# A change to a kernel

A Trainium2 kernel in raw Bass. Each change is traced through the code before it is run; then its result is given, and at the end why.

## The inputs

From the reference program:

~~~python
D_MODEL = 2048
BATCH = 1
SEQ = 256
DEPTH = 2
GRID_W = 64
A_HEAD_DIM = 128
A_WIDTH = D_MODEL // 2
A_HEADS = A_WIDTH // A_HEAD_DIM
HGRN_CHUNK = 64
B_WIDTH = D_MODEL // 2
B_GROUP_DIM = 128
B_GROUPS = B_WIDTH // B_GROUP_DIM
B_CHUNK = 128
IN0_COLS = 5 * A_WIDTH + 2 * B_WIDTH
MIX0_WIDTH = A_WIDTH + B_WIDTH
C_HEAD_DIM = 128
C_Q_HEADS = D_MODEL // C_HEAD_DIM
C_KV_HEADS = C_Q_HEADS // 4
C_GROUP = C_Q_HEADS // C_KV_HEADS
C_Q_BLOCK = 128
ROPE_THETA = 10000.0
IN1_COLS = (C_Q_HEADS + 2 * C_KV_HEADS) * C_HEAD_DIM
MIX1_WIDTH = C_Q_HEADS * C_HEAD_DIM
D_FF = 5632
CONV_W = 3
N_EVEN = (DEPTH + 1) // 2
N_ODD = DEPTH // 2
ALPHA = (2.0 * DEPTH) ** 0.25
BETA = (8.0 * DEPTH) ** -0.25
LN_EPS = 1e-5
RMS_EPS = 1e-6
DEPTH_2 = 1
D_RNN = 2048
RNN_BLOCKS = 16
RNN_BLOCK_W = D_RNN // RNN_BLOCKS
CONV_W_2 = 4
LRU_C = 8.0
HEAD_DIM = 128
HEADS_PER_GROUP = 8
DILATED_GROUPS = ((128, 1), (512, 4), (2048, 16))
N_GROUPS = len(DILATED_GROUPS)
ATTN_BLOCK = 128
def setup_inputs(seed=0):
    out = dict(first_inputs(seed))
    for name, value in second_inputs(seed + 1).items():
        if name != "x":
            out[name + "_2"] = value
    return out
def setup_inputs(seed=0):
    import zlib
    import numpy as np
    out = dict(_drawn_inputs(seed))
    spreads = {}
    factors = {'hgrn_lb_table': 4.589,
     'hgrn_norm_g': 8.0,
     'gmlp_ln_g': 8.0,
     'gmlp_ln_b': 8.0,
     'gmlp_bias': 8.0,
     'q_norm_g': 8.0,
     'k_norm_g': 8.0,
     'ffn_conv_b': 3.836,
     'b_rg_2': 8.0,
     'b_ig_2': 8.0,
     'ln_post_g_2': 3.938}
    for name, (base, spread) in spreads.items():
        noise = np.random.default_rng([zlib.crc32(name.encode()), seed]).standard_normal(out[name].shape)
        drawn = base * np.exp(spread * noise) if base else spread * noise
        out[name] = __import__('jax').numpy.asarray(drawn.astype(out[name].dtype))
    for name, factor in factors.items():
        out[name] = (out[name] * factor).astype(out[name].dtype)
    return out
~~~

## The kernel

This version passes the check below. Parts that the changes do not touch are left out, as marked.

~~~python
import math
from contextlib import ExitStack
import numpy as np
import concourse.bass as bass
from concourse import mybir
from concourse.alu_op_type import AluOpType as ALU
F32 = mybir.dt.float32
F32R = mybir.dt.float32r
I32 = mybir.dt.int32
ACT = mybir.ActivationFunctionType
AX = mybir.AxisListType.X
P = 128
T = 256
DM = 2048
MT = DM // P
# ... lines 16 to 27 left out
STAGES = [("mix0_in", 14, 4), ("mix0_out", 4, 4),
          ("up0", 2 * FG, 4), ("down0", 4, FT // CK),
          ("attn_in", 6, 4), ("attn_out", 4, 4),
          ("up1", 2 * FG, 4), ("down1", 4, FT // CK),
          ("rnn_in", 8, 4), ("half0", 10, 4), ("half1", 10, 4), ("gates", 8, 4),
          ("dil_out", 4, 2), ("rnn_out", 4, 4), ("last_out", 4, 4)]
TASK0, CHUNK0, NTASK, NCHUNK_OF = {}, {}, {}, {}
_t = _c = 0
for _name, _n, _k in STAGES:
    TASK0[_name], CHUNK0[_name], NTASK[_name], NCHUNK_OF[_name] = _t, _c, _n, _k
    _t += _n
    _c += _n * _k
NCHUNKS = _c
_READY = ["mix0_in", "mix0_out", "up0", "attn_in", "attn_out", "up1", "rnn_in"]
# ... lines 42 to 56 left out
CONS = [("ident", P), ("seg_start", T), ("fw_mask", 4 * P), ("bw_mask", 4 * P),
# ... lines 58 to 65 left out
def program(nc, d):
    ctx = ExitStack()
    with ctx:
# ... lines 69 to 89 left out
        ident = place("ident", [P, P])
# ... lines 91 to 105 left out
        acc = ctx.enter_context(nc.psum_tensor("acc", [P, 8, 2 * T], F32))
# ... lines 107 to 117 left out
        acc_free = sem("acc_free")
# ... lines 119 to 132 left out
        var_ready = sem("var_ready")
        rstd_ready = sem("rstd_ready")
        norm_ready = sem("norm_ready")
        out_ready = [sem("out_ready%d" % q) for q in range(4)]
        out_stored = sem("out_stored")
        block = ctx.enter_context(nc.Block())
        on = [name for name, _, _ in STAGES]
        def col(name, i=0, n=1):
            return par[:, bass.ds(PAR0[name] + i, n)]
        def loop(eng, trips, unroll=False):
            if trips == 1 or unroll:
                yield from range(trips)
            else:
                with eng.Fori(0, trips) as i:
                    yield i
        def cast_chunk(act, n, slot):
            act.wait_ge(raw_landed[slot], 16 * (n // 2 + 1) if isinstance(n, int) else n * 8 + (16 - 8 * slot))
            if not isinstance(n, int) or n >= 2:
                act.wait_ge(chunk_used, n - 1)
            nc.scalar.activation(whi[:, slot, :], raw[:, slot, :], ACT.Copy).then_inc(weights_hi, 1)
        def split_chunk(dve, n, slot):
# ... lines 154 to 160 stand in the diff
                    for c in range(1, nch):
                        at_c = t * nch + c
                        n = CHUNK0[name] + i * (per * nch) + at_c
                        if not isinstance(n, int) or n + 1 < NCHUNKS:
                            piece(eng, n + 1, (at_c + 1) % 2)
                        if between:
                            between(i, t, c)
                        if c == nch - 1:
# ... lines 169 to 178 stand in the diff
                if unroll or hi - lo == 1:
                    yield from range(lo, hi)
                else:
                    with eng.Fori(lo, hi) as i:
                        yield i
        def multiply(pe, name, moving, ready=None, cuts=(), extra=None, banks_read=None):
            per, nch = 2, NCHUNK_OF[name]
            for i in spans(pe, name, cuts):
                for t in range(per):
                    pe.wait_ge(acc_free, TASK0[name] + i * per + t + 1)
                    if banks_read:
                        banks_read(i, t)
                    for c in range(nch):
                        at_c = t * nch + c
                        s = at_c % 2
                        if extra:
                            extra(i, t, c)
                        if t == 0 and ready:
                            ready(pe, c)
                        pe.wait_ge(weights_split, CHUNK0[name] + i * (per * nch) + at_c + 1)
                        for f in range(CF):
                            bank = 4 * t + f
                            for kk in range(CK):
# ... lines 202 to 205 left out
                                if k == 0:
                                    nc.tensor.matmul(*both, start=True, stop=False)
                                    last = nc.tensor.matmul(*rest, start=False, stop=False)
                                else:
                                    nc.tensor.matmul(*rest, start=False, stop=False)
                                    last = nc.tensor.matmul(*both, start=False,
                                                            stop=(k == CK * nch - 1))
                        last.then_inc(chunk_used, 1)
# ... lines 214 to 225 left out
        def dve_store(first_tile):
            def after(i, t, task, n):
                nc.vector.wait_ge(chunk_used, n + 1)
                for f in range(CF):
                    o = read_out(u[:, bass.ds(first_tile + i * 8 + t * 4 + f, 1), :].squeeze(1), 4 * t + f)
                o.then_inc(acc_free, 1)
            return after
        def dve_residual():
            def after(i, t, task, n):
# ... lines 235 to 237 left out
                o.then_inc(acc_free, 1)
# ... lines 239 to 248 left out
        def act_square(occ, m, src):
# ... lines 250 to 252 left out
            else:
                nc.scalar.wait_ge(acc_free, TASK0["last_out"] + m + 3)
            nc.scalar.wait_ge(sq_used, n + 1)
            nc.scalar.activation(esq[:], src[:, 4 * m:4 * m + 4, :], ACT.Square).then_inc(sq_ready, 1)
        def act_between(occ, src):
            def between(i, t, c):
                if c == 2 and i + t:
                    act_square(occ, 2 * i + t - 1, src)
            return between
        def pool_sums(occ, src):
            pool = nc.gpsimd
            if occ == 5:
                pool.wait_ge(acc_free, TASK0["last_out"] + 3)
# ... lines 266 to 345 left out
        def hi_part(act, q, src, dst=None):
            dst = xhl[:, 4 * q:4 * q + 4, :] if dst is None else dst
            nc.scalar.activation(dst[:, :, 0:T], src, ACT.Copy).then_inc(x_hi, 1)
        def dve_norm(occ, nxt):
            dve = nc.vector
            for q in range(4):
# ... lines 352 to 358 left out
                if nxt and q:
                    lo_part(dve, q - 1, z[:, 4 * q - 4:4 * q, :], READY0[nxt] + q)
        def act_affine(occ, g, b, nxt, off, quarters):
            act = nc.scalar
            for q in quarters:
# ... lines 364 to 369 left out
                if nxt:
# ... lines 371 to 376 left out
        def late_act(name, between):
            def run(i, t, c):
                if isinstance(i, int) and (i, t, c) == (0, 0, 1):
                    occ, ln, layer = NORM_BEFORE[name]
                    act_affine(occ, ln + "_g", ln + "_b", name, layer * MT, (3,))
                if between:
                    between(i, t, c)
            return run
        def late_dve(name, between):
            def run(i, t, c):
                if isinstance(i, int) and (i, t, c) == (0, 0, 1):
                    lo_part(nc.vector, 3, z[:, 12:16, :], READY0[name] + 4)
                between(i, t, c)
            return run
# ... lines 391 to 409 left out
        def dve_pad(i, t, task, n):
# ... lines 411 to 413 left out
            o.then_inc(acc_free, 1)
        def dve_conv(layer):
            def between(i, t, c):
# ... lines 417 to 426 left out
                elif not isinstance(i, int) or i > 0:
# ... lines 428 to 434 left out
            return between, value
# ... lines 436 to 466 left out
        hg = {n: sem("hg_" + n) for n in (
            "sig", "gate", "key", "log", "diff", "exp", "klast", "kmid", "ktok_ps", "ktok", "vtok_ps", "vtok",
# ... lines 469 to 473 left out
        def flat(x):
            return x.rearrange("p a n -> p (a n)")
# ... lines 476 to 485 left out
        def hgrn_in_act(i, t, c):
# ... lines 487 to 491 left out
            if c == 1 and 0 <= j < 4:
                act.wait_ge(acc_free, j + 3)
                act.activation(tiles(F0 + 4 * j), tiles(F0 + 4 * j), ACT.Sigmoid).then_inc(hg["sig"], 1)
            if c == 1 and VT0 <= j < VT0 + 2:
                act.wait_ge(acc_free, j + 3)
# ... lines 497 to 499 left out
            if c == 2 and 0 <= task - 3 < 4:
                k = task - 3
                act.wait_ge(hg["ktok_ps"], k + 1)
                for b in range(2):
                    o = act.activation(flat(tiles(L0 + 4 * k + 2 * b, 2)), acc[:, b0 + b, :], ACT.Copy)
# ... lines 505 to 513 left out
            if c == 3 and IT0 <= j < IT0 + 2:
                act.wait_ge(hg["vtok_ps"], j - IT0 + 1)
                for b in range(2):
                    o = act.activation(flat(tiles(4 * j + 2 * b, 2)), acc[:, b0 + 2 + b, :], ACT.Copy)
                o.then_inc(hg["vtok"], 1)
# ... lines 519 to 531 left out
            if c == 3 and task == 9:
                act.wait_ge(gm["tok_ps"], 1)
                for b in range(4):
                    o = act.activation(flat(tiles(V0 + 2 * b, 2)), acc[:, b0 + b, :], ACT.Copy)
                o.then_inc(gm["tok"], 1)
            if c == 1 and GT0 <= j < GT0 + 2:
                act.wait_ge(acc_free, j + 3)
                act.activation(tiles(4 * j), tiles(4 * j), ACT.Silu).then_inc(hg["silu"], 1)
        def hgrn_in_dve(i, t, c):
# ... lines 541 to 585 left out
            if c == 3 and task == 11:
                dve.wait_ge(gm["out_ps"], 1)
                for b in range(4):
                    o = dve.tensor_tensor(flat(tiles(UU0 + 2 * b, 2)), flat(tiles(UU0 + 2 * b, 2)),
# ... lines 590 to 616 left out
        def hgrn_in_pe(i, t, c):
# ... lines 618 to 621 left out
            if 0 <= k < 4 or task == 7 or task == 9 or task == 11 or IT0 <= j < IT0 + 2:
                pe.wait_ge(acc_free, task + 2)
            if 0 <= k < 4:
# ... lines 625 to 627 left out
                for f in range(4):
                    for b in range(2):
                        x = 2 * f + b
                        o = pe.transpose(acc[:, b0 + x // 4, (x % 4) * P:(x % 4 + 1) * P],
                                         u[:, L0 + 4 * k + f, b * P:(b + 1) * P], ident[:])
# ... lines 633 to 635 left out
            if IT0 <= j < IT0 + 2:
                for f in range(4):
                    for b in range(2):
                        x = 2 * f + b
                        o = pe.transpose(acc[:, b0 + 2 + x // 4, (x % 4) * P:(x % 4 + 1) * P],
                                         u[:, 4 * j + f, b * P:(b + 1) * P], ident[:])
                o.then_inc(hg["vtok_ps"], 1)
            if task == 9:
                pe.wait_ge(gm["affine"], 1)
                for x in range(2 * HT):
                    o = pe.transpose(acc[:, b0 + x // 4, (x % 4) * P:(x % 4 + 1) * P],
                                     u[:, V0 + x // 2, (x % 2) * P:(x % 2 + 1) * P], ident[:])
# ... lines 648 to 656 left out
        def hgrn_in_read(i, t):
# ... lines 658 to 660 left out
            if IT0 <= task - 2 < IT0 + 2:
                pe.wait_ge(hg["vtok"], task - 1 - IT0)
# ... lines 663 to 676 left out
        def hgrn_act(act):
            act.wait_ge(acc_free, TASK0["mix0_out"] + 2)
            act.dma_start(flat(bwm[:]), d["con"][:, CON0["bw_mask"]:CON0["bw_mask"] + 4 * P]).then_inc(hg["masks"], 16)
            hgrn_in_act(7, 0, 1)
            for g in range(NG):
                act.wait_ge(hg["qdiff"], g + 1)
                act.activation(qmid[:, g % 2], qmid[:, g % 2], ACT.Exp).then_inc(hg["qexp"], 1)
                for dr, last in enumerate((SEG - 1, 0)):
                    f = tiles(ftile(g, 2 * dr), 2)
                    act.activation(decay[:, ftile(g, 2 * dr):ftile(g, 2 * dr) + 2, :], f[:, :, last:T:SEG], ACT.Exp)
# ... lines 687 to 697 left out
            rn = osq.rearrange("p (b a) n -> p b (a n)", b=4)
            act.activation(rn, acc[:, 4:8, :], ACT.Ln, bias=eps[:, 1:2], scale=1.0 / P)
            act.drain()
            for b in range(2):
                act.activation(osq[:, 4 * b:4 * b + 4, :], osq[:, 4 * b:4 * b + 4, :], ACT.Exp, scale=-0.5)\
                   .then_inc(hg["rn"], 1)
            act.wait_ge(hg["done"], 1)
            hi_part(act, 0, tiles(Q0))
        def hgrn_dve(dve):
            def qdiff(g):
                for dr in range(2):
                    f = tiles(ftile(g, 2 * dr), 2)
                    o = dve.tensor_tensor(segs(qmid[:, g % 2, 2 * dr:2 * dr + 2, :]), segs(f),
                                          seg_point(f, POINTS[dr][0]), ALU.subtract)
                o.then_inc(hg["qdiff"], 1)
            qdiff(0)
            for g in range(NG):
                s, q = g % 2, tiles(Q0 + 2 * g, 2)
                if g + 1 < NG:
                    qdiff(g + 1)
                dve.wait_ge(hg["qexp"], g + 1)
# ... lines 719 to 724 stand in the diff
                    for a in range(4):
                        sg = j if a < 2 else NSEG - 1 - j
                        kv, st = kv_place(a, sg), lambda j: state[:, s, 3 * a + j, :]
                        if j == 0:
                            o = dve.tensor_copy(st(j), kv)
                        else:
                            o = dve.scalar_tensor_tensor(st(j), st(j - 1), decay[:, ftile(g, a), sg:sg + 1], kv,
                                                         ALU.mult, ALU.add)
                    if j < 2:
                        dve.drain()
                o.then_inc(hg["state"], 1)
                if g == 0:
                    dve.wait_ge(hg["masks"], 16)
                    dve.wait_ge(hg["zeroed"], 1)
                dve.wait_ge(hg["score_ps"], g + 1)
                for dr, mask in enumerate((fwm, bwm)):
                    o = dve.copy_predicated(prob[:, s, 4 * dr:4 * dr + 4, :], mask[:].bitcast(I32),
                                            acc[:, 1 + dr, :].rearrange("p (a n) -> p a n", a=4))
                o.then_inc(hg["prob"], 1)
                if g:
                    hgrn_take(dve, g - 1)
            hgrn_take(dve, NG - 1)
            for q in (2, 3):
                lo_part(dve, q, tiles(UU0 - 8 + 4 * q), READY0["mix0_out"] + q - 1)
# ... lines 749 to 757 left out
            lo_part(dve, 0, tiles(Q0), READY0["mix0_out"] + 3)
        def hgrn_take(dve, g):
            dve.wait_ge(hg["qcum"], g + 1)
            dve.wait_ge(hg["out_ps"], g + 1)
            dve.tensor_copy(flat(tiles(Q0 + 2 * g, 2)), acc[:, 7 * (g % 2), :]).then_inc(hg["out"], 1)
        def hgrn_pool(pool):
            hgrn_in_pool(pool)
            pool.wait_ge(chunk_used, CHUNK0["mix0_out"])
# ... lines 766 to 772 left out
        def hgrn_pe(pe):
# ... lines 774 to 790 left out
            pe.wait_ge(acc_free, TASK0["mix0_out"] + 2)
# ... lines 792 to 817 left out
            for b in range(4):
                pe.wait_ge(hg["sq"], b + 1)
                o = nc.tensor.matmul(acc[:, 4 + b, :], ones[:], flat(osq[:, 2 * b:2 * b + 2, :]), start=True, stop=True)
# ... lines 821 to 829 left out
        at_ = {n: sem("at_" + n) for n in (
            "con", "sq", "ms_ps", "rn", "g", "rot_ps", "cos", "rot", "turned", "vtok_ps", "vtok", "score_ps", "max",
            "exp", "prob", "ptok_ps", "ptok", "out_ps", "hi", "lo")}
# ... lines 833 to 837 left out
        def since(i, t, lo, hi):
            j = 2 * i + t - 1 if isinstance(i, int) else i * 2 + (t - 1)
            return j if not isinstance(i, int) or lo <= j < hi else None
        def heads(first, j):
            return u[:, bass.ds(j * 4 + first, 4), :]
        def since(i, t, lo, hi):
            j = 2 * i + t - 1 if isinstance(i, int) else i * 2 + (t - 1)
            return j if not isinstance(i, int) or lo <= j < hi else None
        def flat(x):
            return x.rearrange("p a n -> p (a n)")
        def norm_turn_act(i, t, c):
# ... lines 849 to 851 left out
            if c == 1:
                act.wait_ge(acc_free, TASK0["attn_in"] + j + 3)
# ... lines 854 to 861 left out
        def norm_turn_dve(i, t, c):
# ... lines 863 to 882 left out
        def norm_turn_pe(i, t, c):
# ... lines 884 to 887 left out
            pe.wait_ge(acc_free, TASK0["attn_in"] + j + 3)
            pe.wait_ge(at_["sq"], j + 1)
            for h in range(2):
                o = pe.matmul(acc[:, b0 + h, :], ones[:], flat(r_sq[:, 2 * h:2 * h + 2, :]), start=True, stop=True)
# ... lines 892 to 894 left out
            for h in range(2):
                o = pe.matmul(acc[:, b0 + 2 + h, :], perm1[:], flat(r_g[:, 2 * h:2 * h + 2, :]), start=True, stop=True)
# ... lines 897 to 902 left out
        def attn_act(act):
            act.wait_ge(acc_free, TASK0["attn_out"] + 2)
            act.wait_ge(at_["vtok_ps"], 1)
            for b in range(2):
                o = act.activation(flat(v_tok[:, 4 * b:4 * b + 4, :]), acc[:, 6 + b, :], ACT.Copy)
            o.then_inc(at_["vtok"], 1)
            for n in range(NUNIT + 1):
                if n < NUNIT:
                    s = n % 2
                    act.wait_ge(at_["max"], n + 1)
                    if n >= 2:
                        act.wait_ge(at_["ptok_ps"], n - 1)
# ... lines 915 to 918 left out
                if n:
                    m = n - 1
                    act.wait_ge(at_["ptok_ps"], m + 1)
                    for h in range(2):
                        o = act.activation(p_tok[:, h, :], acc[:, 4 + h, :], ACT.Copy)
                    o.then_inc(at_["ptok"], 1)
                    act.wait_ge(at_["out_ps"], m + 1)
                    act.activation(xhl[:, 2 * m:2 * m + 2, 0:T],
                                   acc[:, 6 + m % 2, :].rearrange("p (h n) -> p h n", h=2), ACT.Copy)\
                       .then_inc(x_hi if m % 2 else at_["hi"], 1)
        def attn_dve(dve):
            for n in range(NUNIT + 2):
                if 1 <= n <= NUNIT:
                    m = n - 1
                    s = m % 2
                    dve.wait_ge(at_["exp"], m + 1)
                    dve.reciprocal(rs[:, s, :], rs[:, s, :])
                    dve.drain()
                    dve.tensor_tensor(p_row[:, s], p_row[:, s], rs[:, s, :].unsqueeze(2).to_broadcast([P, 4, T]),
                                      ALU.mult).then_inc(at_["prob"], 1)
                if n < NUNIT:
                    s = n % 2
                    if n >= 2:
                        dve.drain()
                        dve.wait_ge(at_["exp"], n - 1)
                    dve.wait_ge(at_["score_ps"], n + 1)
                    dve.tensor_reduce(mx[:, s, :], acc[:, 2 * s:2 * s + 2, :].rearrange("p h (b n) -> p (h b) n", b=2),
# ... lines 946 to 951 stand in the diff
                        dve.wait_ge(x_hi, READY0["attn_out"] + m // 2 + 1)
                    else:
                        dve.wait_ge(at_["hi"], m // 2 + 1)
                    dst = xhl[:, 2 * m:2 * m + 2, :]
                    o = dve.tensor_tensor(dst[:, :, T:2 * T], acc[:, 6 + m % 2, :].rearrange("p (h n) -> p h n", h=2),
                                          dst[:, :, 0:T].bitcast(F32), ALU.subtract)
                    o.then_inc(moving_ready if m % 2 else at_["lo"], 1)
        def attn_pool(pool):
            pool.wait_ge(at_["con"], 48)
            for j in loop(pool, NTURN):
                pool.wait_ge(at_["g"], j + 1)
                pool.tensor_tensor(r_cos[:], r_g[:], wide(cos1[:], 4), ALU.mult).then_inc(at_["cos"], 1)
        def attn_pe(pe):
            def scores(n):
                for i in range(4):
                    q = 2 * n + i // 2
                    o = nc.tensor.matmul(acc[:, 2 * (n % 2) + i // 2, (i % 2) * T:(i % 2 + 1) * T],
                                         u[:, q, (i % 2) * P:(i % 2 + 1) * P], u[:, 16 + q // 4, :],
                                         start=True, stop=True)
                o.then_inc(at_["score_ps"], 1)
            pe.wait_ge(acc_free, TASK0["attn_out"] + 1)
# ... lines 973 to 975 left out
            pe.wait_ge(acc_free, TASK0["attn_out"] + 2)
            for g in range(4):
                for b in range(2):
                    o = nc.tensor.transpose(acc[:, 6 + g // 2, (2 * (g % 2) + b) * P:(2 * (g % 2) + b + 1) * P],
                                            u[:, 20 + g, b * P:(b + 1) * P], ident[:])
            o.then_inc(at_["vtok_ps"], 1)
            for n in range(NUNIT):
                pe.wait_ge(at_["prob"], n + 1)
                for i in range(8):
                    h, sb, b = i // 4, i // 2 % 2, i % 2
                    o = nc.tensor.transpose(acc[:, 4 + h, sb * T + b * P:sb * T + (b + 1) * P],
                                            p_row[:, n % 2, 2 * h + b, sb * P:(sb + 1) * P], ident[:])
                o.then_inc(at_["ptok_ps"], 1)
                if n + 2 < NUNIT:
                    scores(n + 2)
                pe.wait_ge(at_["ptok"], n + 1)
                if n == 0:
                    pe.wait_ge(at_["vtok"], 1)
                if n >= 2:
                    if n % 2:
                        pe.wait_ge(moving_ready, READY0["attn_out"] + n // 2)
# ... lines 997 to 1003 left out
            pe.wait_ge(moving_ready, READY0["attn_out"] + 4)
# ... lines 1005 to 1010 left out
        def rnn_act(i, t, c):
# ... lines 1012 to 1045 left out
            if c == 2 and 0 <= q < 4:
                act.wait_ge(acc_free, TASK0["rnn_in"] + 4 + q + 3)
# ... lines 1048 to 1118 left out
        def rnn_pe(i, t, c):
            pe, q = nc.tensor, 2 * i + t - 1
            if c == 3 and 0 <= q < 4:
                if q == 0:
                    pe.wait_ge(ru["con"], 16)
                pe.wait_ge(acc_free, TASK0["rnn_in"] + q + 3)
# ... lines 1125 to 1134 left out
        QD, KD, VD, AG = 2 * MT, 2 * MT + 12, 2 * MT + 24, 2 * MT + 36
# ... lines 1136 to 1141 left out
        (dvt0, dp00, dp10, dt0, dt1, dmx, drs), end = over(
            U0 + 4 * 72 * T, [[P, 6, P], [P, 3 * P], [P, 3 * T], [P, 3, P], [P, 6, P], [P, 2, 2], [P, 2, 2]])
        assert end <= W0
        dvt, dp0, dp1 = (dvt0, dvt1), (dp00, dp01), (dp10, dp11)
        dl = {n: sem("dl_" + n) for n in ("con", "rot_ps", "cos", "rot", "turned", "vtok_ps", "vtok", "score_ps",
                                          "scores_read", "max", "exp", "prob", "ptok_ps", "ptok", "out_ps", "out", "silu", "gated",
                                          "o_done")}
        def dil_act(hf):
            def run(act):
                act.wait_ge(acc_free, TASK0["half%d" % hf] + NTASK["half%d" % hf] + 2)
                for h in range(-1, 4):
                    n, s = h + 4 * hf, h % 2
                    if h >= 0:
                        act.wait_ge(dl["max"], n + 1)
                        act.activation(dp0[s][:], dp0[s][:], ACT.Exp, bias=dmx[:, s, 0:1], accum_out=drs[:, s, 0:1])
                        act.activation(dp1[s][:], dp1[s][:], ACT.Exp, bias=dmx[:, s, 1:2], accum_out=drs[:, s, 1:2])\
                           .then_inc(dl["exp"], 1)
                    if h + 1 < 4:
                        m, r = n + 1, 1 - s
                        act.wait_ge(dl["vtok_ps"], m + 1)
                        act.activation(flat(dvt[r][:])[:, 0:4 * P], acc[:, 3, :], ACT.Copy)
# ... lines 1163 to 1173 stand in the diff
            def run(dve):
                for h in range(-1, 4):
                    n, s = h + 4 * hf, h % 2
                    if h >= 0:
                        dve.wait_ge(dl["exp"], n + 1)
                        dve.reciprocal(drs[:, s, :], drs[:, s, :])
                        dve.drain()
                        dve.tensor_scalar(dp0[s][:], dp0[s][:], drs[:, s, 0:1], None, ALU.mult)
                        dve.tensor_scalar(dp1[s][:], dp1[s][:], drs[:, s, 1:2], None, ALU.mult)\
                           .then_inc(dl["prob"], 1)
                    if h + 1 < 4:
# ... lines 1185 to 1191 stand in the diff
                        dve.scalar_tensor_tensor(dp1[r][:, 2 * T:3 * T], acc[:, 2, 0:T], SCALE,
                                                 mask1[:, 2 * T:3 * T], ALU.mult, ALU.add)\
                           .then_inc(dl["scores_read"], 1)
                        dve.drain()
                        dve.tensor_reduce(dmx[:, r, 0:1], dp0[r][:], AX, ALU.max)
# ... lines 1197 to 1202 stand in the diff
                dve.wait_ge(dl["silu"], hf + 1)
                dve.drain()
                o = u[:, OD + 4 * hf:OD + 4 * hf + 4, :]
                dve.tensor_tensor(o, o, u[:, AG:AG + 4, :], ALU.mult).then_inc(dl["gated"], 1)
            return run
        def dil_pool(hf):
            def run(pool):
                pool.wait_ge(dl["con"], 80)
                def cos(j):
                    pool.wait_ge(acc_free, j + (TASK0["half%d" % hf] + 3))
                    if hf or not isinstance(j, int):
                        pool.wait_ge(dl["turned"], j + 6 * hf)
                    pool.tensor_tensor(t_cos[:], heads(QD, j), wide(cos2[:], 4), ALU.mult).then_inc(dl["cos"], 1)
                cos(0)
                with pool.Fori(1, 6) as j:
                    cos(j)
            return run
        def turn_dve(hf):
            def between(i, t, c):
                dve, j = nc.vector, since(i, t, 0, 6)
                if j is None:
                    return
                if c == 2:
                    dve.drain()
                    dve.wait_ge(dl["rot_ps"], j + 6 * hf + 1)
                    dve.tensor_tensor(t_rot[:], acc[:, 4 * (1 - t):4 * (1 - t) + 2, :].rearrange(
                        "p b (a n) -> p (b a) n", a=2), wide(sin2[:], 4), ALU.mult).then_inc(dl["rot"], 1)
                elif c == 3:
                    dve.drain()
                    dve.wait_ge(dl["cos"], j + 6 * hf + 1)
                    dve.tensor_tensor(heads(QD, j), t_rot[:], t_cos[:], ALU.add).then_inc(dl["turned"], 1)
            return between
        def turn_pe(hf):
            def extra(i, t, c):
                pe, j = nc.tensor, since(i, t, 0, 6)
                if j is None or c != 2:
                    return
                pe.wait_ge(acc_free, j + (TASK0["half%d" % hf] + 3))
                for h in range(2):
                    o = pe.matmul(acc[:, 4 * (1 - t) + h, :], perm2[:],
                                  flat(u[:, bass.ds(j * 4 + (QD + 2 * h), 2), :]), start=True, stop=True)
                o.then_inc(dl["rot_ps"], 1)
            return extra
        def turn_read(hf):
            def banks_read(i, t):
                j = since(i, t, 1, 7)
                if j is not None:
                    nc.tensor.wait_ge(dl["rot"], j + 6 * hf)
# ... lines 1251 to 1268 stand in the diff
                            q, k = u[:, QD + 4 * g + m, :], u[:, KD + 4 * g + m, :]
                            nc.tensor.matmul(acc[:, 0, g * P:(g + 1) * P], q[:, 0:P], k[:, 0:P], start=True, stop=True)
# ... lines 1271 to 1295 stand in the diff
        pre_norm = sem("pre_norm")
        pre_scaled = sem("pre_scaled")
        gates_sig = sem("gates_sig")
        merged = sem("merged")
        fin = sem("fin")
        def pre_act(act):
            act_rstd(5)
            for q in range(4):
                act.wait_ge(pre_norm, q + 1)
                for m in range(4 * q, 4 * q + 4):
                    act.activation(u[:, m, :], u[:, m, :], ACT.Copy, scale=pcol("ln_pre_g_2", m))
                act.drain()
                hi_part(act, q, u[:, 4 * q:4 * q + 4, :])
            act.dma_start(w_gates[:], d["w_gates"]).then_inc(ru["con"], 16)
        def pre_dve(dve):
            dve_rms(5, DM, acc[:, 0, 0:T])
            dve.wait_ge(rstd_ready, 6)
            for q in range(4):
                dve.tensor_tensor(u[:, 4 * q:4 * q + 4, :], z[:, 4 * q:4 * q + 4, :], wide(rstd[:], 4), ALU.mult)\
                   .then_inc(pre_norm, 1)
                if q:
                    lo_part(dve, q - 1, u[:, 4 * q - 4:4 * q, :], READY0["rnn_in"] + q)
# ... lines 1318 to 1321 left out
        def gates_act(i, t, c):
            act = nc.scalar
            if isinstance(i, int) and (i, t) == (0, 0) and c < 3:
# ... lines 1325 to 1327 left out
            if c == 1 and j is not None:
                act.wait_ge(acc_free, TASK0["gates"] + j + 3)
                act.activation(heads(GR, j), heads(GR, j), ACT.Sigmoid).then_inc(gates_sig, 1)
        def gates_dve(i, t, c):
            if isinstance(i, int) and (i, t) == (0, 0) and c > 1:
                lo_part(nc.vector, 0, tiles(OD + 4 * (c - 2)), READY0["dil_out"] + c - 1, four_hidden(DX + 4 * (c - 2)))
        def rnn_split_act(i, t, c):
            if i == 0:
                if t == 0:
                    nc.scalar.wait_ge(chunk_used, CHUNK0["dil_out"])
# ... lines 1338 to 1343 left out
        def dve_gated(which):
            def after(i, t, task, n):
# ... lines 1346 to 1351 left out
                o.then_inc(acc_free, 1)
# ... lines 1353 to 1368 left out
        def dve_last(i, t, task, n):
            nc.vector.wait_ge(chunk_used, n + 1)
            for f in range(CF):
                o = read_out(u[:, Y0 + 8 * i + 4 * t + f, :], 4 * t + f)
                if f == CF - 1:
                    o.then_inc(acc_free, 1)
# ... lines 1375 to 1382 left out
        def final_quarter(eng, q):
            y, out = tiles(Y0 + 4 * q), z[:, 4 * q:4 * q + 4, :]
            eng.tensor_tensor(y, y, wide(rstd[:], 4), ALU.mult)
            eng.drain()
            eng.tensor_tensor(out, out, y, ALU.add).then_inc(out_ready[q], 1)
# ... lines 1388 to 1396 left out
        FIRST_TILE = {"mix0_in": 0, "attn_in": 0, "rnn_in": 0, "half0": QD, "half1": QD, "gates": 2 * MT}
        LNS = {"mix0_out": (0, "ln1", 0, "up0"), "down0": (1, "ln2", 0, "attn_in"),
               "attn_out": (2, "ln1", 1, "up1"), "down1": (3, "ln2", 1, None)}
        @block.sync
        def _(sp):
# ... lines 1402 to 1404 left out
            with sp.Fori(1, NCHUNKS // 2) as i:
# ... lines 1406 to 1413 left out
        def _(pool):
            for name in on:
# ... lines 1416 to 1423 left out
                elif name.startswith("half"):
# ... lines 1425 to 1432 left out
        def _(act):
# ... lines 1434 to 1436 left out
            def con(dst, name, n, s):
                dst = dst if len(dst.shape) == 2 else flat(dst)
                act.dma_start(dst, d["con"][:, CON0[name]:CON0[name] + n]).then_inc(s, 16)
            for dst, name, n in ((ident[:], "ident", P), (seg1[:], "seg_start", T), (fwm[:], "fw_mask", 4 * P)):
# ... lines 1441 to 1448 left out
            for name in on:
                end = name == STAGES[-1][0]
                if name in LNS:
                    occ, ln, layer, nxt = LNS[name]
                    def square_between(i, t, c):
                        if name == "mix0_out" and (i, t, c) == (0, 0, 1):
# ... lines 1455 to 1457 left out
                    drive(act, name, cast_chunk, None, unroll=True, between=square_between)
                    act_square(occ, 3, z)
                    if name == "down0":
                        act.wait_ge(chunk_used, CHUNK0["attn_in"])
# ... lines 1462 to 1465 left out
                    act_affine(occ, ln + "_g", ln + "_b", nxt, layer * MT, range(3 if nxt else 4))
                    if name == "down1":
                        pre_act(act)
                elif name.startswith("up"):
                    drive(act, name, cast_chunk, act_silu(int(name[2])), between=late_act(name, None), peel=(1,))
                elif name == "gates":
                    drive(act, name, cast_chunk, None, between=gates_act, peel=(1,))
                    gates_act(4, 0, 1)
                elif name == "dil_out":
                    drive(act, name, cast_chunk, None, between=rnn_split_act, unroll=True)
                elif name == "rnn_out":
                    drive(act, name, cast_chunk, None, between=merge_act, unroll=True)
                    merge_act(2, 0, 1)
                elif name == "last_out":
                    y = u[:, Y0:Y0 + MT, :]
                    drive(act, name, cast_chunk, None, unroll=True, between=act_between(5, y))
                    act_square(5, 3, y)
                    act_rstd(6)
                elif name == "mix0_in":
                    drive(act, name, cast_chunk, None, between=hgrn_in_act, unroll=True)
                elif name == "attn_in":
                    drive(act, name, cast_chunk, None, between=late_act(name, norm_turn_act), peel=(1,))
                elif name == "rnn_in":
                    drive(act, name, cast_chunk, None, between=rnn_act, unroll=True)
                else:
                    drive(act, name, cast_chunk, None, unroll=end)
# ... lines 1492 to 1497 left out
                elif name.startswith("half"):
                    dil_act(int(name[4]))(act)
        @block.vector
        def _(dve):
            dve.memset(ones[:], 1.0)
            dve.memset(eps[:, 0:1], LN_EPS)
            dve.memset(eps[:, 1:2], RMS_EPS).then_inc(acc_free, 2)
            for c, s in enumerate((hid_ready, sq_used, dl["out"])):
                dve.memset(eps[:, 2 + c:3 + c], 0.0).then_inc(s, 1)
            for q in range(4):
                lo_part(dve, q, z[:, 4 * q:4 * q + 4, :], q + 1)
                if q == 0:
                    split_chunk(dve, 0, 0)
            split_chunk(dve, 1, 1)
# ... lines 1512 to 1521 left out
            for name in on:
                end = name == STAGES[-1][0]
                if name in LNS:
                    occ, ln, layer, nxt = LNS[name]
                    def residual_between(i, t, c):
# ... lines 1527 to 1529 left out
                        if name == "mix0_out" and (i, t, c) == (0, 0, 1):
                            lo_part(dve, 1, tiles(Q0 + 4), READY0[name] + 4)
                        dve_between(i, t, c)
                    drive(dve, name, split_chunk, dve_residual(), unroll=True, between=residual_between)
                    dve_mean_var(1 + occ, DM)
                    dve_norm(occ, nxt)
                    if name == "down1":
                        pre_dve(dve)
                elif name.startswith("up"):
                    dve.drain()
                    for pad in (gpad, vpad):
                        dve.memset(pad[:, :, 0:1], 0.0)
                        dve.memset(pad[:, :, T + 1:T + 2], 0.0)
                    dve.drain()
                    between, value = dve_conv(int(name[2]))
                    drive(dve, name, split_chunk, dve_pad, between=late_dve(name, between), peel=(1,))
                    last_value = value
                elif name == "gates":
                    drive(dve, name, split_chunk, dve_store(FIRST_TILE[name]), between=gates_dve, peel=(1,))
                elif name == "dil_out":
                    drive(dve, name, split_chunk, dve_gated(0), between=rnn_split_dve, unroll=True)
                elif name == "rnn_out":
                    drive(dve, name, split_chunk, dve_gated(1), between=merge_dve, unroll=True)
                    merge_dve(2, 0, 2)
                elif name == "last_out":
                    drive(dve, name, split_chunk, dve_last, between=scale_dve, unroll=True)
                    scale_dve(2, 0, 2)
# ... lines 1557 to 1570 stand in the diff
                    hgrn_dve(dve)
                elif name == "attn_in":
                    attn_dve(dve)
                elif name == "rnn_in":
                    rnn_dve(4, 0, 3)
                    dve.wait_ge(dl["con"], 80)
                elif name.startswith("half"):
                    dil_dve(int(name[4]))(dve)
        @block.tensor
        def _(pe):
            for name in on:
                if name in ("down0", "down1"):
                    multiply(pe, name, hid_moving, hid_from(int(name[4])))
                elif name == "dil_out":
                    multiply(pe, name, lambda k, a, b: hid[:, DX + k, a:b], ready_from(name))
                elif name == "last_out":
                    multiply(pe, name, hid_moving, ready_from(name))
                elif name == "mix0_out":
                    multiply(pe, name, lambda k, a, b: xhl[:, (k + HT) % MT, a:b], ready_from(name), (1,),
                             banks_read=hgrn_read)
                elif name.startswith("half"):
                    hf = int(name[4])
                    if hf == 0:
                        pe.wait_ge(dl["con"], 80)
                    multiply(pe, name, x_moving, None, (1, 3, 4), turn_pe(hf), turn_read(hf))
                elif name == "gates":
# ... lines 1597 to 1614 left out
                elif name.startswith("half"):
# ... lines 1616 to 1618 left out
def constants():
# ... lines 1620 to 1624 left out
    put("ident", np.eye(P))
# ... lines 1626 to 1635 left out
    half, n2 = P // 2, P // 4
    inv = np.exp(np.float32(-math.log(10000.0)) * np.arange(0, half, 2, dtype=np.float32) / half).astype(np.float32)
    pos = np.where((p < half)[:, None], (t // 64)[None, :], (t % 64)[None, :]).astype(np.float32)
    first = p % half < n2
# ... lines 1640 to 1657 left out
def kernel(**inputs):
# ... lines 1659 to 1663 left out
    def half(h):
        return [first + 2 * g + h for first in (8, 14, 20) for g in range(3)] + [26 + h]
    first = [2, 3, 4, 5, 12, 13, 6, 7, 10, 11, 0, 1, 8, 9]
    parts = [tasks(a["w_in_ab"][0], first), tasks(np.roll(a["w_out_ab"][0], -HT * P, 0)), tasks(a["ffn_up"][0], pairs), tasks(a["ffn_down"][0]),
             tasks(a["w_in_attn"][0]), tasks(a["w_out_attn"][0]), tasks(a["ffn_up"][1], pairs),
             tasks(a["ffn_down"][1]), win2[0:8], win2[half(0)], win2[half(1)], win2[28:36],
             tasks(a["w_attn_out_2"][0]), tasks(a["w_rnn_out_2"][0]), tasks(a["w_o_2"][0])]
    weights = np.concatenate([x.reshape(-1, P, CHUNK) for x in parts])
    assert weights.shape[0] == NCHUNKS
# ... lines 1673 to 1693 left out
~~~

## The check

Each version is built for the chip and then run in the instruction-level simulator with its race detector on. The run must end, and the outputs must be finite and agree with the reference within bounds. A version can fail by a data race, a semaphore race, a deadlock, NaN or inf, wrong values, a read of memory that it has not written, or a refusal by the build. The simulator fills memory that was never written with NaN and refuses most reads of bytes that still belong to an earlier tile.

## Change 1, to the kernel above

~~~diff
--- before.py
+++ after.py
@@ -154,7 +154,8 @@
             dve.wait_ge(weights_hi, n + 1)
             nc.vector.tensor_tensor(wlo[:, slot, :], raw[:, slot, :], whi[:, slot, :].bitcast(F32),
                                     ALU.subtract).then_inc(weights_split, 1)
-        def drive(eng, name, piece, after_task, unroll=False, between=None, peel=()):
+        def drive(eng, name, piece, after_task, unroll=False, between=None, peel=(),
+                  defer=False):
             per, nch = 2, NCHUNK_OF[name]
             for i in spans(eng, name, peel, unroll):
                 for t in range(per):
@@ -169,10 +170,12 @@
                             last = t == 1 and isinstance(i, int) and i == NTASK[name] // 2 - 1
                             if last and after_task:
                                 after_task(i, t, TASK0[name] + i * per + t, n)
-                            if not isinstance(n, int) or n + 2 < NCHUNKS:
+                            if not (last and defer) and (not isinstance(n, int) or n + 2 < NCHUNKS):
                                 piece(eng, n + 2, at_c % 2)
                             if not last and after_task:
                                 after_task(i, t, TASK0[name] + i * per + t, n)
+        def split_deferred(dve, nxt):
+            split_chunk(dve, CHUNK0[nxt] + 1, 1)
         def spans(eng, name, cuts, unroll=False):
             cuts = [0, *cuts, NTASK[name] // 2]
             for lo, hi in zip(cuts, cuts[1:]):
@@ -719,6 +722,8 @@
                 for dr in range(2):
                     o = dve.tensor_tensor(qmid[:, s, 2 * dr:2 * dr + 2, :], qmid[:, s, 2 * dr:2 * dr + 2, :], q, ALU.mult)
                 o.then_inc(hg["qmid"], 1)
+                if g == 0:
+                    split_deferred(dve, "mix0_out")
                 dve.wait_ge(hg["cumexp"], g + 1)
                 dve.wait_ge(hg["kv_ps"], g + 1)
                 for j in range(3):
@@ -946,6 +951,8 @@
                                       AX, ALU.max)
                     dve.drain()
                     dve.tensor_scalar(mx[:, s, :], mx[:, s, :], -SCALE, None, ALU.mult).then_inc(at_["max"], 1)
+                    if n == 1:
+                        split_deferred(dve, "attn_out")
                 if n >= 2:
                     m = n - 2
                     if m % 2:
@@ -1163,11 +1170,12 @@
                         act.activation(flat(dvt[r][:])[:, 4 * P:6 * P], acc[:, 4, 0:2 * P], ACT.Copy)\
                            .then_inc(dl["vtok"], 1)
                     if h >= 0:
-                        act.wait_ge(dl["ptok_ps"], n + 1)
-                        act.activation(flat(dt0[:]), acc[:, 5, 0:3 * P], ACT.Copy)
-                        act.activation(flat(dt1[:])[:, 0:4 * P], acc[:, 6, :], ACT.Copy)
-                        act.activation(flat(dt1[:])[:, 4 * P:6 * P], acc[:, 7, 0:2 * P], ACT.Copy)\
-                           .then_inc(dl["ptok"], 1)
+                        act.wait_ge(dl["ptok_ps"], 3 * n + 1)
+                        act.activation(flat(dt1[:])[:, 4 * P:6 * P], acc[:, 7, 0:2 * P], ACT.Copy).then_inc(dl["ptok"], 1)
+                        act.wait_ge(dl["ptok_ps"], 3 * n + 2)
+                        act.activation(flat(dt0[:]), acc[:, 5, 0:3 * P], ACT.Copy).then_inc(dl["ptok"], 1)
+                        act.wait_ge(dl["ptok_ps"], 3 * n + 3)
+                        act.activation(flat(dt1[:])[:, 0:4 * P], acc[:, 6, :], ACT.Copy).then_inc(dl["ptok"], 1)
                 act.activation(u[:, AG:AG + 4, :], u[:, AG:AG + 4, :], ACT.Silu).then_inc(dl["silu"], 1)
             return run
         def dil_dve(hf):
@@ -1185,7 +1193,7 @@
                         m, r = n + 1, 1 - s
                         dve.wait_ge(dl["score_ps"], m + 1)
                         if h >= 1:
-                            dve.wait_ge(dl["ptok_ps"], m - 1)
+                            dve.wait_ge(dl["ptok_ps"], 3 * (m - 1))
                         dve.scalar_tensor_tensor(dp0[r][:], acc[:, 0, 0:3 * P], SCALE, mask0[:], ALU.mult, ALU.add)
                         dve.scalar_tensor_tensor(dp1[r][:, 0:2 * T], acc[:, 1, :], SCALE, mask1[:, 0:2 * T],
                                                  ALU.mult, ALU.add)
@@ -1197,6 +1205,8 @@
                         dve.tensor_reduce(dmx[:, r, 1:2], dp1[r][:], AX, ALU.max)
                         dve.drain()
                         dve.tensor_scalar(dmx[:, r, :], dmx[:, r, :], -1.0, None, ALU.mult).then_inc(dl["max"], 1)
+                        if h < 0:
+                            split_deferred(dve, "gates" if hf else "half1")
                     if h >= 0:
                         dve.wait_ge(dl["out_ps"], n + 1)
                         dve.tensor_copy(u[:, OD + 4 * hf + h, :], acc[:, 7, T:2 * T]).then_inc(dl["out"], 1)
@@ -1251,18 +1261,12 @@
             return banks_read
         def dil_pe(hf):
             def run(pe):
-                pe.wait_ge(acc_free, TASK0["half%d" % hf] + NTASK["half%d" % hf] + 2)
+                pe.wait_ge(acc_free, TASK0["half%d" % hf] + NTASK["half%d" % hf] + 1)
                 pe.wait_ge(dl["turned"], 6 * hf + 6)
                 for h in range(-1, 4):
                     n, s = h + 4 * hf, h % 2
                     if h + 1 < 4:
                         m = h + 1
-                        if h >= 0:
-                            pe.wait_ge(dl["vtok"], n + 1)
-                        for i in range(6):
-                            o = nc.tensor.transpose(acc[:, 3 + i // 4, (i % 4) * P:(i % 4 + 1) * P],
-                                                    u[:, VD + 4 * (i // 2) + m, (i % 2) * P:(i % 2 + 1) * P], ident[:])
-                        o.then_inc(dl["vtok_ps"], 1)
                         if h >= 0:
                             pe.wait_ge(dl["scores_read"], n + 1)
                         for g in range(3):
@@ -1271,25 +1275,39 @@
                             o = nc.tensor.matmul(acc[:, 1 + g // 2, (g % 2) * T:(g % 2 + 1) * T], q[:, P:2 * P], k,
                                                  start=True, stop=True)
                         o.then_inc(dl["score_ps"], 1)
+                        if h >= 0:
+                            pe.wait_ge(dl["vtok"], n + 1)
+                        else:
+                            pe.wait_ge(acc_free, TASK0["half%d" % hf] + NTASK["half%d" % hf] + 2)
+                        for i in range(6):
+                            o = nc.tensor.transpose(acc[:, 3 + i // 4, (i % 4) * P:(i % 4 + 1) * P],
+                                                    u[:, VD + 4 * (i // 2) + m, (i % 2) * P:(i % 2 + 1) * P], ident[:])
+                        o.then_inc(dl["vtok_ps"], 1)
                     if h < 0:
                         continue
                     pe.wait_ge(dl["prob"], n + 1)
                     if n:
                         pe.wait_ge(dl["out"], n + 1)
-                    for g in range(3):
-                        nc.tensor.transpose(acc[:, 5, g * P:(g + 1) * P], dp0[s][:, g * P:(g + 1) * P], ident[:])
-                    for i in range(6):
-                        o = nc.tensor.transpose(acc[:, 6 + i // 4, (i % 4) * P:(i % 4 + 1) * P],
+                    for i in (4, 5):
+                        o = nc.tensor.transpose(acc[:, 7, (i - 4) * P:(i - 3) * P],
                                                 dp1[s][:, i * P:(i + 1) * P], ident[:])
                     o.then_inc(dl["ptok_ps"], 1)
-                    pe.wait_ge(dl["ptok"], n + 1)
+                    for g in range(3):
+                        o = nc.tensor.transpose(acc[:, 5, g * P:(g + 1) * P], dp0[s][:, g * P:(g + 1) * P], ident[:])
+                    o.then_inc(dl["ptok_ps"], 1)
+                    for i in range(4):
+                        o = nc.tensor.transpose(acc[:, 6, i * P:(i + 1) * P], dp1[s][:, i * P:(i + 1) * P], ident[:])
+                    o.then_inc(dl["ptok_ps"], 1)
+                    pe.wait_ge(dl["ptok"], 3 * n + 2)
                     pe.wait_ge(dl["vtok"], n + 1)
                     for g in range(3):
                         nc.tensor.matmul(acc[:, 7, T:T + P], dvt[s][:, 2 * g, :], dt0[:, g, :],
                                          start=(g == 0), stop=(g == 2))
-                    for i in range(6):
+                    for i in (4, 5, 0, 1, 2, 3):
+                        if i == 0:
+                            pe.wait_ge(dl["ptok"], 3 * n + 3)
                         o = nc.tensor.matmul(acc[:, 7, T + P:2 * T], dvt[s][:, i, :], dt1[:, i, :],
-                                             start=(i == 0), stop=(i == 5))
+                                             start=(i == 4), stop=(i == 3))
                     o.then_inc(dl["out_ps"], 1)
                 pe.wait_ge(dl["out"], 4 * hf + 5)
             return run
@@ -1557,14 +1575,16 @@
                     final_dve(dve)
                 elif name == "mix0_in":
                     dve.wait_ge(con_landed, 48)
-                    drive(dve, name, split_chunk, dve_store(FIRST_TILE[name]), between=hgrn_in_dve, unroll=True)
+                    drive(dve, name, split_chunk, dve_store(FIRST_TILE[name]), between=hgrn_in_dve, unroll=True,
+                          defer=True)
                 elif name == "attn_in":
-                    drive(dve, name, split_chunk, dve_store(FIRST_TILE[name]), between=late_dve(name, norm_turn_dve), peel=(1,))
+                    drive(dve, name, split_chunk, dve_store(FIRST_TILE[name]), between=late_dve(name, norm_turn_dve),
+                          peel=(1, 2), defer=True)
                 elif name == "rnn_in":
                     drive(dve, name, split_chunk, dve_store(FIRST_TILE[name]), between=rnn_dve, unroll=True)
                 elif name.startswith("half"):
                     drive(dve, name, split_chunk, dve_store(FIRST_TILE[name]), between=turn_dve(int(name[4])),
-                          peel=(1, 3, 4))
+                          peel=(1, 3, 4), defer=True)
                 else:
                     drive(dve, name, split_chunk, dve_store(FIRST_TILE[name]), unroll=end)
                 if name == "mix0_in":
~~~

### Trace

1. The diff, hunk by hunk.
 - `drive` gains `defer`. With it, the last trip skips `piece(eng, n + 2, ...)`. `split_deferred` splits chunk `CHUNK0[nxt] + 1` into slot 1 (`raw`, `whi`, `wlo`, `weights_split`).
 - `hgrn_dve` calls it at `g == 0`, and `attn_dve` at `n == 1`.
 - `dil_act` splits the `ptok` copies in three: bank 7, bank 5, bank 6. `ptok_ps` and `ptok` now count three per head.
 - `dil_dve` waits `3 * (m - 1)` on `ptok_ps`, and does the deferred split at `h < 0`.
 - `dil_pe` starts on `acc_free` one lower, does scores (banks 0-2) before V transposes (banks 3-4), and reorders the probability transposes and the second output group.
 - Three callers pass `defer=True`; `attn_in` gets `peel=(1, 2)`.

2. Is the deferred chunk the skipped one? With `nch` = 4 the last trip has t=1, c=3, at_c=7, and n = CHUNK0[next]-1. `piece(n + 1)` gives CHUNK0[next] in slot 0, still done. The skipped one is n+2 = CHUNK0[next]+1, slot 7%2 = 1, exactly what `split_deferred` names. STAGES puts mix0_out after mix0_in, attn_out after attn_in, half1 after half0 and gates after half1, so all four names fit.

3. Does `weights_split` keep its order? Its increments come from Vector in program order. The next stage's `drive` starts at c=1 with chunk CHUNK0+2, after the deferred split, so value CHUNK0+2 still means chunk CHUNK0+1. Each deferred call runs once per stage.

4. Could `last` be false, so the chunk is split twice? It needs an integer i. mix0_in is unrolled. half has cuts 0,1,3,4,5, so i=4 is an integer. attn_in has 3 trips, and peel (1,2) makes every span length one, so i=2 is an integer. With the old (1,) it would not have been; the peel closes that.

5. The peel also makes i=1 an integer in `late_dve` and `norm_turn_dve`. `late_dve` tests (0,0,1), unchanged. `since` gives j = 2i+t-1: 1, 2, 3, 4 for the later tasks, the same as the register loop. The body of `norm_turn_dve` is left out, so an `isinstance` guard inside it cannot be checked. At the final task the store now precedes no split; it waits `chunk_used` n+1 itself.

6. Can the deferred split wait for ever? It waits `weights_hi` >= CHUNK0+2. Scalar's `drive` has no `defer`, so the cast runs at the end of its own stage loop, before `hgrn_act`, `attn_act` or `dil_act`. That cast waits `chunk_used`, met by the finished stage. PE takes no weights inside the attention sections. The raw load for this slot needs the split of chunk CHUNK0-1, done long before. The sync engine's lines are left out, but later raw loads serve only later chunks. No cycle.

7. Does the added split race on slot 1? `whi` slot 1 is written only after `act.wait_ge(chunk_used, n - 1)`, so PE has finished the old chunk in `whi` and `wlo`. `weights_hi` carries that to Vector. At `g == 0` the neighbours are the `qmid` multiply and the state updates; at `n == 1` the `mx` scaling. They share no bytes with the split through a stated name.

8. Early scores: `acc_free` starts at 2, so T0+N+1 means tasks through T0+N-2 have been read. Task N-2 has t=0, banks 0-3. The last task, t=1, still has Vector reading banks 4-7. Scores write banks 0, 1, 2 only. Their operands, tiles QD to QD+23, come from j=0..5, and `turned` >= 6*hf+6 is awaited. The rotation reads of banks are before `turned`. No conflict there.

9. V transposes write banks 3 and 4. At h=-1 PE first waits T0+N+2, so bank 4 is read out; V tasks 6 to 8 are stored by then. For later heads `vtok` >= n+1 means Scalar has read head n from banks 3-4. The removed-and-moved waits are all present.

10. Probability transposes, head n=0: PE writes bank 7 columns 0-255 (`ptok_ps` 1), bank 5 (2), bank 6 (3). Scalar reads 7, 5, 6 after 1, 2, 3 respectively, so while PE fills 5 or 6, Scalar is on an earlier, different bank. For n=3: counts 10, 11, 12; for n=7: 22, 23, 24. Both sides agree, with n global across halves.

11. Output matmuls write bank 7 while Scalar may still read. PE waits `ptok` >= 3n+2, so the reads of bank 7 and bank 5 are complete; only bank 6 can be in progress. `dt0` and `dt1` blocks 4, 5 are ready at that count; block 0 is preceded by `3 * n + 3`. All right on data and banks.

12. Accumulation: the Trainium skill's PSUM page says `first_mm` clears the written-bits of the whole bank. The first group ends at g=2 before `start=(i == 4)`, which is first in the order 4,5,0,1,2,3; `stop` falls on i=3, last. The groups are not interleaved.

13. Reuse for head n+1: bank 7 waits `out` >= n+2 (seeded with 1), so Vector's copy of head n is finished. Banks 5 and 6 were read under the `ptok` waits. `dt1` is rewritten after `ptok_ps` of the new head, and the TensorE page has matmuls completing in program order, so the old output matmuls are over. `dp0[r]` is rewritten after `3 * (m - 1)`: m=2 waits 3, m=7 waits 18, all earlier heads' three groups.

14. Deadlock in the new order: PE at h needs `scores_read` n+1 and `vtok` n+1, both produced in trip h-1 of Vector and Scalar. It then posts the scores and V that those engines ask for in trip h, and waits `prob` n+1, which Vector posts before its next score wait. `out` for head n-1 comes at the end of Vector's trip h-1, needing `out_ps` n, already posted. The chain advances. The final `out` >= 4*hf+5 still covers Vector's last reads.

15. No printed fault remains. The riskiest access is the bank 7 output write beside Scalar's split copies, closed by `pe.wait_ge(dl["ptok"], 3 * n + 2)` with bank 7 copied first. Residual doubt lies in the hidden `norm_turn_dve` body and any unseen user of `ptok` counts. The forecast is that the check should pass.

Verdict before the run: it passes the check (chance of passing: 88 in 100).

### Result

The version passed the check.

## Why change 1 passed

A near version failed with a data race:

~~~text
PsumBankConflict: PSUM bank conflict (core 0): Activation READ(acc) and the earlier PE WRITE(acc) both use PSUM bank 7, partitions 0-31, and nothing orders them: the earlier instruction is PE instruction #15057 and engine Activation is only synchronized with PE instructions through #15054.
Prior Instruction I-14412 :  PE Matmult out=[dt.float32@acc_set+3840:[[4096, 128], [1, 128]]] in=[dt.float32@over48_110_set+256:[[384, 128], [1, 128]], dt.float32@over45_107_set+512:[[768, 128], [1, 128]]] start_tensor_calc=False stop_tensor_calc=True tile_size=(128, 128) tile_position=(0, 0) 
[cut]
~~~

From that version to this one:

~~~diff
--- before.py
+++ after.py
@@ -1172,10 +1172,9 @@
                     if h >= 0:
                         act.wait_ge(dl["ptok_ps"], 3 * n + 1)
+                        act.activation(flat(dt1[:])[:, 4 * P:6 * P], acc[:, 7, 0:2 * P], ACT.Copy).then_inc(dl["ptok"], 1)
+                        act.wait_ge(dl["ptok_ps"], 3 * n + 2)
                         act.activation(flat(dt0[:]), acc[:, 5, 0:3 * P], ACT.Copy).then_inc(dl["ptok"], 1)
-                        act.wait_ge(dl["ptok_ps"], 3 * n + 2)
+                        act.wait_ge(dl["ptok_ps"], 3 * n + 3)
                         act.activation(flat(dt1[:])[:, 0:4 * P], acc[:, 6, :], ACT.Copy).then_inc(dl["ptok"], 1)
-                        act.wait_ge(dl["ptok_ps"], 3 * n + 3)
-                        act.activation(flat(dt1[:])[:, 4 * P:6 * P], acc[:, 7, 0:2 * P], ACT.Copy)\
-                           .then_inc(dl["ptok"], 1)
                 act.activation(u[:, AG:AG + 4, :], u[:, AG:AG + 4, :], ACT.Silu).then_inc(dl["silu"], 1)
             return run
@@ -1290,22 +1289,24 @@
                     if n:
                         pe.wait_ge(dl["out"], n + 1)
+                    for i in (4, 5):
+                        o = nc.tensor.transpose(acc[:, 7, (i - 4) * P:(i - 3) * P],
+                                                dp1[s][:, i * P:(i + 1) * P], ident[:])
+                    o.then_inc(dl["ptok_ps"], 1)
                     for g in range(3):
                         o = nc.tensor.transpose(acc[:, 5, g * P:(g + 1) * P], dp0[s][:, g * P:(g + 1) * P], ident[:])
                     o.then_inc(dl["ptok_ps"], 1)
-                    for i in range(6):
-                        o = nc.tensor.transpose(acc[:, 6 + i // 4, (i % 4) * P:(i % 4 + 1) * P],
-                                                dp1[s][:, i * P:(i + 1) * P], ident[:])
-                        if i in (3, 5):
-                            o.then_inc(dl["ptok_ps"], 1)
-                    pe.wait_ge(dl["ptok"], 3 * n + 1)
+                    for i in range(4):
+                        o = nc.tensor.transpose(acc[:, 6, i * P:(i + 1) * P], dp1[s][:, i * P:(i + 1) * P], ident[:])
+                    o.then_inc(dl["ptok_ps"], 1)
+                    pe.wait_ge(dl["ptok"], 3 * n + 2)
                     pe.wait_ge(dl["vtok"], n + 1)
                     for g in range(3):
                         nc.tensor.matmul(acc[:, 7, T:T + P], dvt[s][:, 2 * g, :], dt0[:, g, :],
                                          start=(g == 0), stop=(g == 2))
-                    for i in range(6):
-                        if i in (0, 4):
-                            pe.wait_ge(dl["ptok"], 3 * n + 2 + i // 4)
+                    for i in (4, 5, 0, 1, 2, 3):
+                        if i == 0:
+                            pe.wait_ge(dl["ptok"], 3 * n + 3)
                         o = nc.tensor.matmul(acc[:, 7, T + P:2 * T], dvt[s][:, i, :], dt1[:, i, :],
-                                             start=(i == 0), stop=(i == 5))
+                                             start=(i == 4), stop=(i == 3))
                     o.then_inc(dl["out_ps"], 1)
                 pe.wait_ge(dl["out"], 4 * hf + 5)
~~~

The riskiest place is bank 7. It holds the transposes of `dp1` blocks 4 and 5 in columns 0 to 255 and both output sums from column T, so Scalar's copy and PE's output matmuls meet in one bank at disjoint columns. The Trainium skill says a collision goes by bank and quadrant, not by address.

Here bank 7 is transposed and copied first. Scalar's increments run 3n+1 for bank 7, 3n+2 for bank 5 and 3n+3 for bank 6, so `pe.wait_ge(dl["ptok"], 3 * n + 2)` puts PE's first output write after the bank 7 read. Before the change one `ptok` increment followed all three copies, which gave the same cover.

The near version copied bank 7 last and let PE go on at `3 * n + 1`, with only bank 5 read. The message's matmul writes offset 3840 = 7 × 512 + 256, column T of bank 7, and has stop set: the g = 2 matmul of the first sum. It is PE #15057, three past the #15054 to which Scalar was synchronized, which fits three output matmuls. The message cuts off before naming Scalar's read; likely it is the bank 7 copy into `dt1`.

On a chip. No chip run of this version is shown, and a pass in the simulator leaves that open.

The trace in hindsight. The forecast was right. Step 11 decided it: at `3 * n + 2` the reads of banks 7 and 5 are over and only bank 6 can be in progress. Step 13 is false in "all earlier heads' three groups": `3 * (m - 1)` covers heads 0 to m-2, so 18 at m=7 covers heads 0 to 5 and leaves out head 6. The reuse still holds, since `dp0[r]` last held head m-2. Step 5 left the `norm_turn_dve` body open and step 6 the sync engine's loads; the pass shows neither failed in the simulator.

To carry over. When one completion count over several PSUM copies is split into stages, list the bank each stage reads and check that any matmul released early writes a bank whose read is already counted, even where the columns differ.
